# A change to a kernel

A Trainium2 kernel in raw Bass. Each change is traced through the code before it is run; then its result is given, and at the end why.

## The inputs

From the reference program:

~~~python
D_MODEL = 1024
BATCH = 1
SEQ = 256
DEPTH = 2
DEC_BATCH = 1
DEC_SEQ = 32
PAST_LEN = 256
CHUNK = 64
Q_BLOCK = 128
A_HEADS = 8
A_KV_HEADS = 2
A_HEAD_DIM = 64
IDX_HEADS = 8
IDX_DIM = 64
TOPK_MAX = 256
B_HEADS = 4
B_KEY_DIM = 128
B_VAL_DIM = 128
CONV_WIDTH = 4
D_FF = 2816
N_EXPERTS = 8
TOP_K = 2
D_FF_EXPERT = 3584
LN_EPS = 1e-5
RMS_EPS = 1e-6
DEEPNORM_ALPHA = (2 * DEPTH) ** 0.25
DEEPNORM_BETA = (8 * DEPTH) ** -0.25
A_Q = A_HEADS * A_HEAD_DIM
A_KV = A_KV_HEADS * A_HEAD_DIM
B_QK = B_HEADS * B_KEY_DIM
B_V = B_HEADS * B_VAL_DIM
B_CONV_CH = 2 * B_QK + B_V
SPLIT_WIDTHS = (A_Q, A_KV, A_KV, IDX_HEADS * IDX_DIM, IDX_DIM, IDX_HEADS,
                B_CONV_CH, B_HEADS, B_HEADS, B_V, 2 * D_MODEL)
SPLIT_POINTS = tuple(int(s) for s in np.cumsum(SPLIT_WIDTHS)[:-1])
D_IN = int(sum(SPLIT_WIDTHS))
N_DENSE = (DEPTH + 1) // 2
N_MOE = DEPTH // 2
ALIBI_SLOPES = tuple(2.0 ** (-8.0 * (h + 1) / A_HEADS) for h in range(A_HEADS))
~~~

The reference program's inputs, by name, type and shape:

~~~text
x_prompt: float32 [1, 256, 1024]
x_sample: float32 [1, 32, 1024]
cache_k: float32 [2, 1, 256, 2, 64]
cache_v: float32 [2, 1, 256, 2, 64]
cache_idx_k: float32 [2, 1, 256, 64]
state_conv: float32 [2, 1, 3, 1536]
state_gdn: float32 [2, 1, 4, 128, 128]
ln_in_g: float32 [1024]
ln_in_b: float32 [1024]
w_in: float32 [2, 1024, 5456]
conv_w: float32 [2, 4, 1536]
a_log: float32 [2, 4]
dt_bias: float32 [2, 4]
gnorm_g: float32 [2, 128]
w_oa: float32 [2, 512, 1024]
w_ob: float32 [2, 512, 1024]
w_out: float32 [2, 1024, 1024]
ln1_g: float32 [2, 1024]
ln1_b: float32 [2, 1024]
ln2_g: float32 [2, 1024]
ln2_b: float32 [2, 1024]
ffn_w1: float32 [1, 1024, 2816]
ffn_w3: float32 [1, 1024, 2816]
ffn_w2: float32 [1, 2816, 1024]
moe_router: float32 [1, 1024, 8]
moe_w1: float32 [1, 8, 1024, 3584]
moe_w3: float32 [1, 8, 1024, 3584]
moe_w2: float32 [1, 8, 3584, 1024]
~~~

## The kernel

This version passes the check below. Parts that the changes do not touch are left out, as marked.

~~~python
from contextlib import ExitStack
import concourse.bass as bass
from concourse import mybir
F32 = mybir.dt.float32
F32R = mybir.dt.float32r
I32 = mybir.dt.int32
U32 = mybir.dt.uint32
ALU = mybir.AluOpType
ACT = mybir.ActivationFunctionType
AX = mybir.AxisListType
P = 128
D = 1024
KD = D // P
SEQ, DEC, PAST = 256, 32, 256
T = SEQ + DEC
TILES = [(0, 128), (128, 128), (256, DEC)]
NT = len(TILES)
DEPTH = 2
CHUNK = 64
A_HEADS, A_KV, HD = 8, 2, 64
IH = 8
B_HEADS, BD = 4, 128
CW = 4
CCH = 3 * B_HEADS * BD
CT = CCH // P
D_FF, D_FFE, NE = 2816, 3584, 8
# ... lines 27 to 40 left out
K_SMP = SEQ + PAST
# ... lines 42 to 45 left out
CI = (CW - 1) + SEQ + (CW - 1) + DEC
CO = CI - (CW - 1)
# ... lines 48 to 51 left out
RING, SLOT = 6, 2048
WS = 3
AHEAD = WS - 1
CAP = 128
ROUNDS = -(-T // CAP)
def program(nc, A, OUT, upto=99):
    ctx = ExitStack()
    with ctx:
# ... lines 60 to 64 left out
        ring = sb("ring", [P, RING * SLOT])
# ... lines 66 to 69 left out
        mv = sb("mv", [P, NT, 2])
# ... lines 71 to 80 left out
        before = sb("before", [P, P])
# ... lines 82 to 85 left out
        wsm = sb("wsm", [P, NT, 16])
        sel = sb("sel", [P, 8, 8])
        eps = sb("eps", [P, 2])
        def layout(*tensors):
            with ExitStack() as mem:
                return [mem.enter_context(nc.sbuf_tensor(*t)) for t in (t if len(t) == 3 else (*t, F32) for t in tensors)]
# ... lines 92 to 100 stand in the diff
            ("pad", [P, OAB0 - CT * CO - B_HEADS * T - ARENA - A_HEADS * P - 2 * NT * (PAST + DEC) - 4 * P]), ("oaT", [P, 4, T]), ("obT", [P, 4, T]))
        wh, wl, oabh, oabl, mTh, mTl, mo_ = layout(
            ("wh", [P, WS, SLOT], F32R), ("wl", [P, WS, SLOT], F32R),
            ("oabh", [P, 8, T], F32R), ("oabl", [P, 8, T], F32R),
            ("mTh", [P, KD, T], F32R), ("mTl", [P, KD, T], F32R), ("mo_", [P, 2, 2 * T]))
        GATE0 = CT * CO + B_HEADS * T + ARENA
        assert 2 * WS * SLOT + 4 * KD * T + 4 * T <= GATE0 and GATE0 + 2 * KD * T <= OAB0
        _, tanhs = layout(("under", [P, GATE0]), ("tanhs", [P, 2 * KD, T]))
        DSM0 = GATE0 + 2 * KD * T
        _, dsm = layout(("below_small", [P, DSM0]), ("dsm", [P, OAB0 - DSM0]))
        _, hTh, hTl, slT, gfull, gTh, gTl = layout(
            ("parts", [P, 2 * WS * SLOT]), ("hTh", [P, KD, T], F32R), ("hTl", [P, KD, T], F32R),
            ("slT", [P, 2, T]), ("gfull", [P, 2, T]),
            ("gTh", [P, D_FF // P, T], F32R), ("gTl", [P, D_FF // P, T], F32R))
        assert 2 * WS * SLOT + (2 * KD + 4 + D_FF // P + 8) * T <= SHARED - 2 * D
        _, yT = layout(("splits", [P, 2 * WS * SLOT]), ("yT", [P, KD, T]))
        _, xgh, xgl, gEh, gEl, htok, htokh, oh, ohT, yh, yl, experts = layout(
            ("weights", [P, 2 * WS * SLOT]), ("xgh", [P, KD, CAP], F32R), ("xgl", [P, KD, CAP], F32R),
            ("gEh", [P, D_FFE // P, CAP], F32R), ("gEl", [P, D_FFE // P, CAP], F32R), ("htok", [P, NT, D]),
            ("htokh", [P, NT, D], F32R), ("oh", [P, NT, CAP], F32R), ("ohT", [P, NT, P], F32R),
            ("yh", [P, D], F32R), ("yl", [P, D], F32R), ("experts", [P, 1800]))
        _, htokl = layout(("above", [P, 2 * WS * SLOT + 2 * KD * CAP + 2 * (D_FFE // P) * CAP]), ("htokl", [P, NT, D], F32R))
        _, gb_all = layout(("below", [P, SHARED - 2 * D]), ("gb", [P, 2, D]))
# ... lines 124 to 128 left out
        class Area:
            def __init__(self, where=None):
                self.at, self.where = 0, arena if where is None else where
            def __call__(self, *dims):
                n = 1
                for d in dims:
                    n *= d
                v = self.where[:, self.at:self.at + n]
                self.at += n
                assert self.at <= self.where.shape[1], (self.at, self.where.shape)
                if len(dims) == 2:
                    v = v.rearrange("p (a b) -> p a b", a=dims[0])
                if len(dims) == 3:
                    v = v.rearrange("p (a b c) -> p a b c", a=dims[0], b=dims[1])
                return v
        ar = Area()
# ... lines 145 to 160 left out
        RELU0 = ar.at
# ... lines 162 to 178 left out
        ar.at = STORED0
# ... lines 180 to 255 left out
        first = {}
        for l in range(DEPTH):
            first["project", l] = project_units(l)
            first["gate", l] = merge_units(l)
            first["merge", l] = first["gate", l] + N_GATE
            if l == 0:
                first["mlp", l] = len(units)
                for j in range(N_FFN):
                    unit(mlp_loads(first["mlp", 0], j, A["ffn_w1"][0], A["ffn_w3"][0], A["ffn_w2"][0], D_FF))
        moe0 = first["moe"] = len(units)
        for j in range(N_EXP):
            unit(moe_loads(moe0, j, A["moe_w1"][0, 0], A["moe_w3"][0, 0], A["moe_w2"][0, 0]))
        assert N_EXP % RING == 0
        slot_full = [sem(f"slot_full{s}") for s in range(RING)]
        unit_used = sem("unit_used")
# ... lines 271 to 277 left out
        def load_units(sp, used, most=RING):
            hi = min(used + most, len(units))
            lo, loaded[0] = loaded[0], hi
            for n in range(lo, hi):
                if n >= RING:
                    sp.wait_ge(unit_used, n - RING + 1)
                for dst, src in units[n]:
                    sp.dma_start(dst, src).then_inc(slot_full[n % RING], 16)
        def have(pe, n, experts=0):
            pe.wait_ge(slot_full[n % RING], experts * PER_EXPERT + full_at[n])
        class Release:
            def __init__(self):
                self.due = None
            def mm(self, *a, **k):
                ins = nc.tensor.matmul(*a, **k)
                if self.due:
                    ins.then_inc(self.due, 1)
                    self.due = None
                return ins
        rel = Release()
        hi_ready, split_free = sem("hi_ready"), sem("split_free")
        def split_index(n):
            return sum(1 for m in range(n) if is_split(m))
        def is_split(m):
            return m >= moe0 or any(first[w, l] <= m < first[w, l] + c
                                    for w, l, c in (("merge", 0, N_MERGE), ("merge", 1, N_MERGE), ("mlp", 0, N_FFN)))
        def split_high(act, n, experts=0):
            k = split_index(n)
            have(act, n, experts)
            if k >= WS:
                act.wait_ge(split_free, k - WS + 1 + N_EXP * experts)
            s = (n % RING) * SLOT
            nc.scalar.activation(wh[:, k % WS, :], ring[:, s:s + SLOT], ACT.Copy).then_inc(hi_ready, 1)
        def split_low(dve, n, experts=0):
            k = split_index(n)
            dve.wait_ge(hi_ready, k + 1 + N_EXP * experts)
            s = (n % RING) * SLOT
            nc.vector.tensor_tensor(wl[:, k % WS, :], ring[:, s:s + SLOT], wh[:, k % WS, :].bitcast(F32), ALU.subtract
                                    ).then_inc(unit_used, 1)
        def halves(n, dims):
            k = split_index(n) % WS
            return [w[:, k, :].rearrange("p (a b) -> p a b", a=dims[0]) for w in (wh, wl)]
        def have_split(pe, n, experts=0):
            pe.wait_ge(unit_used, n + 1 + N_EXP * experts)
        def product(out, terms):
            for k, (a, b) in enumerate(terms):
                for q, (x, y) in enumerate(((a[0], b[0]), (a[0], b[1]), (a[1], b[0]))):
                    ins = rel.mm(out, x, y, start=(k == 0 and q == 0), stop=(k == len(terms) - 1 and q == 2))
            return ins
        x_high, x_low = sem("x_high"), sem("x_low")
        def inputs_high(act, at, pairs):
            for j, (x, h, _) in enumerate(pairs):
                nc.scalar.activation(h, x, ACT.Copy).then_inc(x_high, 1)
        def inputs_low(dve, at, pairs):
            for j, (x, h, l) in enumerate(pairs):
                dve.wait_ge(x_high, at + j + 1)
                nc.vector.tensor_tensor(l, x, h.bitcast(F32), ALU.subtract).then_inc(x_low, 1)
# ... lines 335 to 355 left out
        lnrow = arena[0:80, 0:P]
        with nc.Block() as block:
            @block.sync
            def _(sp):
# ... lines 360 to 364 left out
                for j, v in enumerate(vec):
                    sp.dma_start(arena[KD * j:KD * j + KD, 0:P], v.rearrange("(k p) -> k p", p=P)).then_inc(ln_in, 16)
# ... lines 367 to 391 left out
        def masks(pool):
# ... lines 393 to 412 left out
            for i in range(2):
                for half in range(2):
                    k0 = (2 * i + half + 1) * CHUNK
# ... lines 416 to 448 left out
        def norm(call, j, g_vec=None, b_vec=None, final=False):
            gb = gb_all
            with nc.Block() as block:
# ... lines 452 to 465 left out
                def _(dve):
# ... lines 467 to 474 left out
                    nc.vector.tensor_scalar(rstd[:], mv[:, :, 1], LN_EPS, None, ALU.add).then_inc(var_ready, 1)
# ... lines 476 to 511 left out
        y_done, xs_ready, xsq_ready, xsum_done = sem("y_done"), sem("xs_ready"), sem("xsq_ready"), sem("xsum_done")
# ... lines 513 to 518 left out
        def sum_products(pe, q, m):
            S, Q = SUMB[q]
            pe.wait_ge(xs_ready, KD * q + m + 1)
            rel.mm(ps[S][:, 0:T], ones[:], hT[:, m, :], start=(m == 0), stop=(m == KD - 1))
            pe.wait_ge(xsq_ready, KD * q + m + 1)
            if m == 0 and q == 1:
                pe.wait_ge(xs_ready, KD * q + Q + 1)
            rel.mm(ps[Q][:, 0:T], ones[:], sqx[m % 2], start=(m == 0), stop=(m == KD - 1)).then_inc(xsum_done, 1)
        def new_stream(dve, q, m, bank, factor):
            dve.wait_ge(y_done, KD * q + m + 1)
            nc.vector.scalar_tensor_tensor(out=hT[:, m, :], in0=hT[:, m, :], scalar=factor, in1=ps[bank][:, 0:T],
                                           op0=ALU.mult, op1=ALU.add).then_inc(xs_ready, 1)
        def stream_square(act, q, m):
            act.wait_ge(xs_ready, KD * q + m + 1)
# ... lines 533 to 547 left out
        def centred(pool, q):
            pool.wait_ge(nst_ready, 2 * q + 2)
            for k in range(XC_DVE, KD):
                nc.gpsimd.tensor_tensor(hT[:, k, :], hT[:, k, :], mean, ALU.subtract).then_inc(xc_ready, 1)
# ... lines 552 to 568 left out
        def gate_products(pe, l, z0, z1):
            for z in range(z0, z1):
# ... lines 571 to 578 left out
                if k == KD - 1:
# ... lines 580 to 583 left out
                    else:
                        ins.then_inc(unit_used, 1)
        def gates_out(act, l, q0, q1):
            for q in range(q0, q1):
                if q < 2 * KD - 1:
                    act.wait_ge(gate_done, (2 * KD - 1) * l + q + 1)
                else:
                    act.wait_ge(unit_used, first["gate", l] + N_GATE)
# ... lines 592 to 608 left out
        H4 = B_HEADS
        GTRI0 = RELU0
        sq = arena[:, 0:2 * H4 * CO].rearrange("p (h t) -> p h t", h=2 * H4)
        gtri = [arena[:, GTRI0 + H4 * BD * i:GTRI0 + H4 * BD * (i + 1)].rearrange("p (h t) -> p h t", h=H4) for i in range(NT)]
# ... lines 613 to 633 left out
        def front(l):
            u0 = first["project", l]
# ... lines 636 to 653 left out
            with nc.Block() as block:
# ... lines 655 to 674 left out
                def _(pool):
# ... lines 676 to 690 left out
                    nc.gpsimd.tensor_copy(distr[:], ndist[:]).then_inc(pen_ready, 1)
                    pool.wait_ge(silu_ready, CT * l + H4)
                    nc.gpsimd.tensor_tensor(sq[:, 0:H4, :], cT[:, 0:H4, :], cT[:, 0:H4, :], ALU.mult).then_inc(sq_ready, 1)
                    pool.wait_ge(silu_ready, CT * l + 2 * H4)
                    nc.gpsimd.tensor_tensor(sq[:, H4:2 * H4, :], cT[:, H4:2 * H4, :], cT[:, H4:2 * H4, :], ALU.mult).then_inc(sq_ready, 1)
# ... lines 696 to 701 left out
                def _(pe):
# ... lines 703 to 786 left out
                    def logits_sample():
# ... lines 788 to 792 left out
                        for j in range(2):
                            b = logit_bank(2, j)[:, 0:SMAX]
                            nc.tensor.matmul(b, slopes4[0:DEC, j, :], distr[0:DEC, 2, :], start=False, stop=False)
                            nc.tensor.matmul(b, identr4[0:DEC, :], away[0:DEC, 2, :], start=False, stop=True).then_inc(lg_done, 1)
# ... lines 797 to 891 left out
                    for i, (t0, n) in enumerate(TILES):
                        k0 = t0 if i < 2 else K_SMP
                        nc.tensor.transpose(ps[5][0:n, P * i:P * i + P], kT[:, k0:k0 + n], ident[:])
                    for i, (t0, n) in enumerate(TILES):
                        k0 = t0 if i < 2 else K_SMP
# ... lines 897 to 943 left out
                def _(act):
# ... lines 945 to 977 left out
                    def silu(j):
                        act.wait_ge(conv_ready, CT * l + j + 1)
                        nc.scalar.activation(cT[:, j, :], cT[:, j, :], ACT.Silu).then_inc(silu_ready, 1)
# ... lines 981 to 1090 left out
                def _(dve):
# ... lines 1092 to 1144 left out
                    def choose(i):
# ... lines 1146 to 1167 left out
                        nc.vector.tensor_scalar(away[0:n, i, 0:s], sc, TAKEN, -1e30, ALU.not_equal, ALU.mult).then_inc(away_ready, 1)
# ... lines 1169 to 1229 left out
                    for j in range(7, CT):
# ... lines 1231 to 1233 left out
                    nc.vector.tensor_copy(sst[0:8, :], ps[6][0:8, 0:CO]).then_inc(sums_read, 1)
# ... lines 1235 to 1243 left out
        PREP = ["grow", "KK", "ktok", "MdT", "QKT", "MoT", "P2", "vtok", "P2T", "X1", "P4", "P4T", "X2", "P8", "X3", "X3T",
                "B", "BT", "Y1", "B2", "TT", "u", "wT"]
# ... lines 1246 to 1250 left out
        prep_done, prep_dve, prep_act = sem("prep_done"), sem("prep_dve"), sem("prep_act")
        ln_ready, bias_ready, fac_ready = sem("ln_ready"), sem("bias_ready"), sem("fac_ready")
        low_ready, up_ready, eg_ready, qd_ready = sem("low_ready"), sem("up_ready"), sem("eg_ready"), sem("qd_ready")
        n_ready, mo_ready, x_ready, qz_ready = sem("n_ready"), sem("mo_ready"), sem("x_ready"), sem("qz_ready")
        ws_done, vnew_ready, o1_ready, ds_done, s_ready = (sem("ws_done"), sem("vnew_ready"), sem("o1_ready"), sem("ds_done"),
                                                          sem("s_ready"))
# ... lines 1257 to 1290 stand in the diff
            NQ = len(SEQS)
            def at_round(r, i):
                return (l * NR + RN[r]) * NT + i + 1
            def evac_of(r, i):
                if r in BY_DVE:
                    return prep_dve, (l * len(DV) + DV.index(r)) * NT + i + 1
# ... lines 1297 to 1314 left out
            with nc.Block() as block:
                @block.sync
                def _(sp):
                    sp.dma_start(state[:, 1, :, :], A["state_gdn"][l, 0].rearrange("h k v -> k h v")).then_inc(st_in, 16)
                    sp.dma_start(gn[:, 0:1], A["gnorm_g"][l].rearrange("(p a) -> p a", a=1)).then_inc(dl_in, 16)
                    load_units(sp, first["gate", l] + N_GATE - 2)
                    sp.wait_ge(s_ready, NQ * (l + 1))
                    sp.dma_start(OUT["new_gdn_p"][l, 0].rearrange("h k v -> k h v"), state[:, 0, :, :]).then_inc(new_stored, 16)
                    sp.dma_start(OUT["new_gdn_s"][l, 0].rearrange("h k v -> k h v"), state[:, 1, :, :]).then_inc(new_stored, 16)
                    load_units(sp, first["gate", l] + N_GATE)
                    sp.wait_ge(new_stored, 160 * (l + 1))
                @block.gpsimd
                def _(pool):
                    G = nc.gpsimd
                    for i in range(NT):
                        ins = G.memset(tl[i]["QKT"], 0.0)
                    ins.then_inc(qz_ready, 1)
                    for i, (t0, n) in enumerate(TILES):
                        d = tl[i]
                        pool.wait_ge(n_ready, sb_ + i + 1)
                        G.tensor_tensor(d["Mo"][0:n], d["E"][0:n], off16[0:n, 0:n].unsqueeze(1).to_broadcast([n, H4, n]), ALU.mult
                                        ).then_inc(mo_ready, 1)
                    for i, (t0, n) in enumerate(TILES):
                        q0 = min(n, CHUNK)
                        v = tl[i]["wq"][:, :, q0:q0 + n]
                        pool.wait_ge(eg_ready, sb_ + i + 1)
                        G.tensor_tensor(v, v, cT[:, 0:H4, CCOL[i]:CCOL[i] + n], ALU.mult).then_inc(qd_ready, 1)
                @block.tensor
                def _(pe):
# ... lines 1344 to 1373 left out
                        return nc.tensor.matmul(v4(b, P, n)[:, h, :], ones[0:n, :], tl[i]["gtri"][0:n, h, :], start=True, stop=True)
                    def w_turned(i, n, h, b):
                        return nc.tensor.matmul(v4(b, BD, n)[:, h, :], tl[i]["kbG"][0:n, h, :], tl[i]["TT"][0:n, h, :],
                                                start=True, stop=True)
# ... lines 1378 to 1420 left out
                    def decayed(q):
# ... lines 1422 to 1426 left out
                        else:
                            pe.wait_ge(s_ready, NQ * l + (0, 0, 1, 3, 4)[q])
                        if q == 2:
                            pe.wait_ge(vnew_ready, NQ * l + 2)
                            pe.wait_ge(o1_ready, (NQ - 1) * l + 1)
                        if q >= 3:
                            pe.wait_ge(o1_ready, (NQ - 1) * l + q - 1)
# ... lines 1434 to 1437 left out
                            ins = nc.tensor.matmul(a_bank(q)[0:2 * n, BD * h:BD * h + BD], tl[i]["wq"][:, h, cols], state[:, s, h, :],
                                                   start=True, stop=True)
                        ins.then_inc(ws_done, 1)
                    def gained(q):
                        i, n, R, Q, cols, s, ch = step_of(q)
                        pe.wait_ge(vnew_ready, NQ * l + (2, 1, 3, 4, 5)[q])
                        need("u", 2)
                        need("wT", 2)
                        if q >= 2:
                            pe.wait_ge(s_ready, NQ * l + q)
                        for h in range(H4):
                            ins = nc.tensor.matmul(c_bank(q)[:, BD * h:BD * h + BD], tl[i]["kt"][R, h, :], tl[i]["vnew"][R, h, :],
                                                   start=True, stop=True)
                        ins.then_inc(ds_done, 1)
                    def inside(i):
# ... lines 1453 to 1456 left out
                        if i == 1:
                            pe.wait_ge(o1_ready, (NQ - 1) * l + 3)
                        pe.wait_ge(vnew_ready, NQ * l + (3, 5, 2)[i])
# ... lines 1460 to 1489 left out
                            ins = nc.tensor.transpose(v4(ps[O_BANK[i]], BD, n)[:, h, :], tl[i]["on"][rows_, h, :], ident[rows_, rows_])
                        ins.then_inc(ot_done, 1)
                @block.scalar
                def _(act):
                    c = chain(act, "act")
                    out = [0]
                    def gates_to(z):
                        q = min(z // KD, 2 * KD)
                        gates_out(act, l, out[0], q)
                        out[0] = q
# ... lines 1500 to 1507 left out
                    for i, (t0, n) in enumerate(TILES):
                        q0 = min(n, CHUNK)
                        act.wait_ge(prep_dve, evac_of("grow", i)[1])
                        nc.scalar.activation(tl[i]["wq"][:, :, q0:q0 + n], v4(bank("grow", i), P, n), ACT.Exp).then_inc(eg_ready, 1)
                        for h in range(H4):
                            ins = nc.scalar.activation(tl[i]["E"][0:n, h, :], tl[i]["E"][0:n, h, :], ACT.Exp, bias=bE[0:n, i, h:h + 1])
                        ins.then_inc(low_ready, 1)
                    for i, (t0, n) in enumerate(TILES):
                        for h in range(H4):
                            ins = nc.scalar.activation(tl[i]["ET"][0:n, h, :], tl[i]["ET"][0:n, h, :], ACT.Exp, bias=nG[0:n, i, h:h + 1])
                        ins.then_inc(up_ready, 1)
                    def copies(r, dst):
                        for i, (t0, n) in enumerate(TILES):
                            act.wait_ge(prep_done, at_round(r, i))
                            if r == "wT":
                                nq = min(n, CHUNK)
                                for a in range(0, n, nq):
                                    x = 3 * nq if a else 0
                                    ins = nc.scalar.activation(tl[i]["wq"][:, :, x:x + nq], v4(bank(r, i), BD, n)[:, :, a:a + nq],
                                                               ACT.Copy, scale=-1.0)
                                ins.then_inc(prep_act, 1)
                            else:
                                nc.scalar.activation(tl[i][dst][0:n], v4(bank(r, i), n, BD if r == "u" else n), ACT.Copy
                                                     ).then_inc(prep_act, 1)
                    for r in AC:
                        if RN[r] >= 3:
                            gates_to(filled_after(PREP[RN[r] - 2]))
                        copies(r, {"P2": "P", "P2T": "PT", "X3T": "XT"}.get(r, r))
                    def o1(q):
                        i, n, R, Q, cols, s, ch = step_of(q)
                        act.wait_ge(ws_done, (NQ - 1) * l + (1, 0, 2, 3, 4)[q])
                        nc.scalar.activation(tl[i]["o"][Q], v4(a_bank(q), P, BD)[Q], ACT.Copy).then_inc(o1_ready, 1)
                    def squares(i, k):
# ... lines 1541 to 1543 left out
                        for h in range(H4):
                            ins = nc.scalar.activation(osq[rows_, h, :], tl[i]["o"][rows_, h, :], ACT.Square,
                                                       accum_out=rr[rows_, i, h:h + 1])
                        ins.then_inc(ssq_ready, 1)
                    gates_to(FILLED)
                    o1(0)
                    gates_to(FILLED + 2 * STEP_FILL)
                    o1(2)
                    gates_to(FILLED + 4 * STEP_FILL)
                    squares(2, 1)
                    o1(3)
                    gates_to(FILLED + 6 * STEP_FILL)
                    act.wait_ge(ssq_ready, 2 * l + 1)
# ... lines 1557 to 1565 stand in the diff
                def _(dve):
                    c = chain(dve, "dve")
                    V = nc.vector
                    c(V.memset(rr, 1.0))
                    c(V.memset(ssw, 1.0))
                    def allh(m, n):
                        return m[0:n, 0:n].unsqueeze(1).to_broadcast([n, H4, n])
                    def scaled(dst, src, n, f):
                        return V.tensor_tensor(dst[0:n], v4(src, n, BD), f.unsqueeze(2).to_broadcast([n, H4, BD]), ALU.mult)
                    for i, (t0, n) in enumerate(TILES):
                        d = tl[i]
                        dve.wait_ge(prep_done, at_round("grow", i))
                        gr = v4(bank("grow", i), n, n)
                        V.scalar_tensor_tensor(out=d["E"][0:n], in0=gr, scalar=-1.0, in1=allh(negL, n), op0=ALU.mult, op1=ALU.add)
                        V.tensor_tensor(d["ET"][0:n], gr, allh(negU, n), ALU.add).then_inc(prep_dve, 1)
                        if i == 0:
                            dve.wait_ge(ln_ready, l + 1)
                            c.link(V.tensor_tensor(bE, nrm16[:, :, 8:12], nrm16[:, :, 4:8], ALU.subtract))
                            V.tensor_tensor(bE, bE, lb, ALU.subtract).then_inc(bias_ready, 1)
                    dve.wait_ge(fac_ready, l + 1)
                    c.link(V.tensor_tensor(vbf, rqk[:, :, 4:8], beta, ALU.mult))
                    c.link(V.tensor_scalar(sq_, rqk[:, :, 0:4], BD ** -0.5, None, ALU.mult))
# ... lines 1588 to 1592 left out
                    c.link(V.tensor_scalar(s2, s2, 1.0 / BD, None, ALU.mult))
                    for i, (t0, n) in enumerate(TILES):
                        d = tl[i]
                        dve.wait_ge(prep_done, at_round("KK", i))
                        dve.wait_ge(low_ready, sb_ + i + 1)
                        V.scalar_tensor_tensor(out=d["E"][0:n], in0=v4(bank("KK", i), n, n), scalar=-1.0, in1=d["E"][0:n],
                                               op0=ALU.mult, op1=ALU.mult).then_inc(n_ready, 1)
                        dve.wait_ge(n_ready, sb_ + i + 1)
                        V.tensor_tensor(d["Md"][0:n], d["E"][0:n], allh(d16, n), ALU.mult).then_inc(prep_dve, 1)
                    for i, (t0, n) in enumerate(TILES):
                        d = tl[i]
                        dve.wait_ge(prep_done, at_round("ktok", i))
                        scaled(d["kbG"], bank("ktok", i), n, kbGf[0:n, i, :])
                        scaled(d["kt"], bank("ktok", i), n, eT[0:n, i, :]).then_inc(prep_dve, 1)
                    dve.wait_ge(qz_ready, l + 1)
                    for i, (t0, n) in enumerate(TILES):
                        d = tl[i]
# ... lines 1610 to 1612 left out
                        for a in range(0, n, nq):
                            R = slice(a, a + nq)
                            x = 0 if a else nq
                            ins = V.tensor_tensor(d["QKT"][R, :, x:x + nq], qk[R, :, R], d["ET"][R, :, R], ALU.mult)
                        ins.then_inc(prep_dve, 1)
                    for i, (t0, n) in enumerate(TILES):
                        d = tl[i]
                        dve.wait_ge(prep_act, evac_of("MoT", i)[1])
                        V.tensor_tensor(d["X"][0:n], d["MdT"][0:n], allh(ident, n), ALU.add).then_inc(x_ready, 1)
                    for i, (t0, n) in enumerate(TILES):
                        dve.wait_ge(prep_done, at_round("vtok", i))
                        scaled(tl[i]["vb"], bank("vtok", i), n, vbf[0:n, i, :]).then_inc(prep_dve, 1)
# ... lines 1625 to 1634 left out
                    def vnew(q):
# ... lines 1636 to 1638 left out
                        if q == 1:
                            ins = V.tensor_copy(d["vnew"][R], d["u"][R])
                        else:
                            dve.wait_ge(ws_done, (NQ - 1) * l + (1, 0, 2, 3, 4)[q])
                            ins = V.tensor_tensor(d["vnew"][R], v4(a_bank(q), P, BD)[R], d["u"][R], ALU.add)
                        ins.then_inc(vnew_ready, 1)
                    def grown(q, k):
                        i, n, R, Q, cols, s, ch = step_of(q)
                        dve.wait_ge(ds_done, NQ * l + k)
                        dve.wait_ge(ws_done, (NQ - 1) * l + (1, 1, 2, 3, 4)[q])
                        if q == 1:
                            ins = V.tensor_copy(state[:, 0, :, :], v4(c_bank(q), P, BD))
                        else:
                            if q >= 2:
                                dve.wait_ge(s_ready, NQ * l + q)
                            for h in range(H4):
                                ins = V.scalar_tensor_tensor(out=state[:, s, h, :], in0=state[:, s, h, :], scalar=eg[:, 4 * ch + h:4 * ch + h + 1],
                                                             in1=c_bank(q)[:, BD * h:BD * h + BD], op0=ALU.mult, op1=ALU.add)
                        ins.then_inc(s_ready, 1)
                    def joined(i, k, q):
# ... lines 1659 to 1661 left out
                        dve.wait_ge(o1_ready, (NQ - 1) * l + q)
                        if i == 0:
                            dve.wait_ge(oz_ready, l + 1)
                        ins = V.tensor_tensor(tl[i]["o"][rows_], tl[i]["o"][rows_], v4(ps[O_BANK[i]], P, BD)[rows_], ALU.add)
                        ins.then_inc(o_ready, 1)
                    V.memset(tl[0]["o"][CHUNK:2 * CHUNK], 0.0).then_inc(oz_ready, 1)
                    vnew(1)
                    vnew(0)
# ... lines 1670 to 1672 left out
                    vnew(2)
                    grown(2, 3)
                    joined(0, 2, 2)
                    vnew(3)
                    grown(3, 4)
                    vnew(4)
# ... lines 1679 to 1681 left out
                    c.link(V.tensor_tensor(osq, tl[1]["o"], tl[1]["o"], ALU.mult))
                    c.link(V.tensor_reduce(rr[:, 1, :], osq, AX.X, ALU.add))
                    c.link(V.tensor_tensor(rr, rr, s2, ALU.mult))
                    V.tensor_scalar(rr, rr, RMS_EPS, None, ALU.add).then_inc(rms_ready, 1)
                    grown(4, 5)
                    dve.wait_ge(rn_ready, l + 1)
                    c.link(V.tensor_tensor(rr, rr, ssw, ALU.mult))
                    for i in (1, 2, 0):
                        n = TILES[i][1]
# ... lines 1691 to 1696 stand in the diff
                        dve.wait_ge(ot_done, sb_ + k + 1)
                        ob, nq = v4(ps[O_BANK[i]], BD, n), min(n, CHUNK)
                        for a in range(0, n, nq):
                            x = (a + nq) % n
                            ins = V.scalar_tensor_tensor(out=obT[:, :, t0 + a:t0 + a + nq], in0=ob[:, :, x:x + nq], scalar=gn[:, 0:1],
                                                         in1=zT[:, :, t0 + a:t0 + a + nq], op0=ALU.mult, op1=ALU.mult)
                        ins.then_inc(ob_ready, 1)
                    keep(c, "dve")
        m_full, m_hi = sem("m_full"), sem("m_hi")
        mg_done, mg_read, m_ready, mo_done, mo_added = (sem("mg_done"), sem("mg_read"),
# ... lines 1707 to 1713 stand in the diff
                @block.sync
                def _(sp):
                    load_units(sp, u0 + N_MERGE)
                @block.tensor
                def _(pe):
                    for j in range(KD // 2):
                        n = u0 + j
                        w = halves(n, (8, 256))
                        have_split(pe, n)
                        if j >= 2:
                            pe.wait_ge(mg_read, KD * l + 2 * (j - 1))
                        for g in range(2):
                            if j == 0:
                                pe.wait_ge(x_low, at + g + 1)
                            for c in range(2):
                                product(ps[4 * (j % 2) + 2 * g + c][:, 0:T],
# ... lines 1730 to 1762 stand in the diff
                            stream_square(act, q, 2 * j - KD)
                            stream_square(act, q, 2 * j - KD + 1)
                        if j == N_MERGE - AHEAD:
                            nc.scalar.activation(std[:, 0:1], std[:, 0:1], ACT.Sqrt)
                        for c in range(2 if j < KD // 2 else 0):
                            act.wait_ge(m_full, KD * l + 2 * j + c + 1)
# ... lines 1769 to 1777 stand in the diff
                        for c in range(2):
                            if j:
                                dve.wait_ge(m_ready, KD * l + 2 * j + c - 1)
                            for g in range(2):
                                dve.wait_ge(mg_done, 4 * (4 * l + j) + 2 * g + c + 1)
                                ins = nc.vector.scalar_tensor_tensor(out=mo_[:, c, T * g:T * g + T], in0=tanhs[:, (4 * j + 2 * g + c + KD) % (2 * KD), :],
                                                                     scalar=1.0, in1=ps[4 * (j % 2) + 2 * g + c][:, 0:T],
                                                                     op0=ALU.add, op1=ALU.mult)
                            ins.then_inc(mg_read, 1)
                            dve.wait_ge(mg_read, KD * l + 2 * j + c + 1)
                            nc.vector.tensor_tensor(mo_[:, c, 0:T], mo_[:, c, 0:T], mo_[:, c, T:2 * T], ALU.add
                                                    ).then_inc(m_full, 1)
                        for c in range(2):
                            m = 2 * j + c
                            dve.wait_ge(m_hi, KD * l + m + 1)
                            nc.vector.tensor_tensor(mTl[:, m, :], mo_[:, c, 0:T], mTh[:, m, :].bitcast(F32), ALU.subtract
                                                    ).then_inc(m_ready, 1)
                    for j in range(4):
                        split_low(dve, u0 + 4 + AHEAD + j)
# ... lines 1797 to 1802 left out
        def dense_mlp():
            n0 = first["mlp", 0]
            with nc.Block() as block:
# ... lines 1806 to 1809 left out
                def _(pool):
                    centred(pool, 0)
                    for k in range(XC_DVE, KD):
                        pool.wait_ge(h_ready, k + 1)
                        pool.wait_ge(hf_ready, k + 1)
                        nc.gpsimd.tensor_tensor(hTl[:, k, :], hT[:, k, :], hTh[:, k, :].bitcast(F32), ALU.subtract
                                                ).then_inc(hl_pool, 1)
                @block.tensor
                def _(pe):
                    w0 = [halves(n0 + u, (8, 256)) for u in range(2)]
                    have_split(pe, n0 + 1)
                    for k in range(KD):
                        pe.wait_ge(h_ready, k + 1)
                        for u in range(2):
                            for c in range(2):
                                for z in range(2):
                                    rel.mm(ps[2 * u + c][:, 0:T], w0[u][z][:, k, P * c:P * c + P], hTh[:, k, :],
# ... lines 1827 to 1851 left out
                    for j in range(FCH // 2):
# ... lines 1853 to 1857 left out
                        for m, q in ([(m, q) for m in range(KD) for q in range(2)] if end
# ... lines 1859 to 1864 left out
                            if f == FCH - 1:
                                ins.then_inc(y_done, 1)
# ... lines 1867 to 1960 left out
        def moe():
            iu = itmp
            with nc.Block() as block:
                def up_unit(pe, i, u):
# ... lines 1965 to 1979 left out
                    else:
                        ins.then_inc(split_free, 1)
# ... lines 1982 to 1986 left out
                def down_units(pe, i, ahead):
                    for j in range(EDOWN):
# ... lines 1989 to 1998 left out
                        ins.then_inc(split_free, 1)
# ... lines 2000 to 2060 left out
                def hidden_out(act, i):
                    act.wait_ge(split_free, split_index(moe0) + N_EXP * (i + 1))
# ... lines 2063 to 2085 left out
                def expert_vector(dve, i, u, on):
# ... lines 2087 to 2098 left out
                    if q == 3 and 1 <= g <= EGRP:
                        dve.wait_ge(e_high, EGRP * i + g)
                        nc.vector.tensor_tensor(gEl[:, 4 * g - 4:4 * g, :], turned_view(g - 1), gEh[:, 4 * g - 4:4 * g, :].bitcast(F32),
                                                ALU.subtract).then_inc(e_ready, 1)
# ... lines 2103 to 2123 left out
                def expert_loads(sp, i, e, lo):
                    for j in range(lo, N_EXP):
                        sp.wait_ge(unit_used, moe0 + N_EXP * i + j - RING + 1)
# ... lines 2127 to 2154 left out
                def _(pe):
# ... lines 2156 to 2186 left out
                    for e in range(NE):
                        on = e < NE - 1
# ... lines 2189 to 2243 left out
                def _(dve):
# ... lines 2245 to 2265 left out
                    V.tensor_tensor(rw[:, :, 0:1], rtop[:, :, 1:2], rtop[:, :, 0:1], ALU.subtract).then_inc(rt_top, 1)
# ... lines 2267 to 2364 left out
~~~

## The check

Each version is built for the chip and then run in the instruction-level simulator with its race detector on. The run must end, and the outputs must be finite and agree with the reference within bounds. A version can fail by a data race, a semaphore race, a deadlock, NaN or inf, wrong values, a read of memory that it has not written, or a refusal by the build. The simulator fills memory that was never written with NaN and refuses most reads of bytes that still belong to an earlier tile. The race detector takes semaphore waits and drains, with what follows from them, as order. Queue order serves between TensorE's matmuls and transposes, except in the row-tile case below; on another engine it does not order a compute instruction's write after an earlier compute instruction's read, whatever the distance. It also counts as data races, when nothing orders them, two engines on one PSUM bank and 32-partition quadrant, reads included; two matmuls from different row tiles of one tiling mode into one bank and quadrant; and two Pool instructions in which different Q7 cores both read or both write the same 16 partitions, the cores being counted from each operand's start partition. A wait on an engine's compute instruction covers its earlier compute instructions. Most reads of SBUF or PSUM bytes last written under another tensor's name are refused, padding included.

## Change 1, to the kernel above

~~~diff
--- before.py
+++ after.py
@@ -92,9 +92,8 @@
         SHARED = (nc.sbuf_usable_end - nc.sbuf_base) // 4 - 64
         ARENA = 20000
         OAB0 = SHARED - 2 * 4 * T
-        cT, zT, arena, slopes, distr, identr, away, slopes4, identr4, _, oaT, obT = layout(
-            ("cT", [P, CT, CO]),
-            ("zT", [P, B_HEADS, T]), ("arena", [P, ARENA]),
+        cT, arena, zT, slopes, distr, identr, away, slopes4, identr4, _, oaT, obT = layout(
+            ("cT", [P, CT, CO]), ("arena", [P, ARENA]), ("zT", [P, B_HEADS, T]),
             ("slopes", [P, A_HEADS, P], F32R),
             ("distr", [P, NT, PAST + DEC], F32R), ("identr", [P, P], F32R),
             ("away", [P, NT, PAST + DEC], F32R), ("slopes4", [P, 2, P], F32R), ("identr4", [P, P], F32R),
@@ -1257,34 +1256,35 @@
         o2_done, o_ready, ssq_ready, rms_ready, rn_ready = (sem("o2_done"), sem("o_ready"), sem("ssq_ready"), sem("rms_ready"),
                                                             sem("rn_ready"))
         oz_ready, on_ready, ot_done, ob_ready = sem("oz_ready"), sem("on_ready"), sem("ot_done"), sem("ob_ready")
-        da1, da2 = Area(arena[:, 0:RELU0]), Area(arena[:, RELU0:ARENA])
+        MERGE0 = 2 * WS * SLOT + 16 * T - CT * CO
+        da1, dag, da2 = Area(arena[:, 0:GTRI0]), Area(arena[:, GTRI0:GTRI0 + NT * H4 * BD]), Area(arena[:, GTRI0 + NT * H4 * BD:MERGE0])
+        da3 = Area(arena[:, MERGE0:ARENA])
         tl = [{} for _ in range(NT)]
         def give(area, i, w, *names):
             v = area(H4, w)
             for x in names:
                 tl[i][x] = v[:, :, 0:BD if x in ("vnew", "u", "on", "o", "kbG", "kt", "vb") else TILES[i][1]]
         for i in range(NT):
-            assert da2.at + RELU0 == GTRI0 + H4 * BD * i
-            give(da2, i, BD, "gtri", "PT", "P8", "B2", "on")
-        for i in range(NT):
             n = TILES[i][1]
-            give(da1, i, BD, "Md", "P4T", "XT", "vnew")
+            give(dag, i, BD, "gtri", "Md", "P4T", "XT", "vnew")
             give(da1, i, n, "Mo", "X", "TT")
             give(da1, i, BD, "MdT", "u")
-            give(da1, i, BD, "P", "BT", "o")
-            give(da1, i, n, "E", "MoT")
-            give(da2, i, n, "ET", "P4", "B")
-            give(da2 if i < 2 else da1, i, BD, "kbG")
-            give(da2, i, BD, "kt")
+            give(da1 if i < 2 else da2, i, n, "E", "MoT")
+            give(da1, i, n, "ET", "P4", "B")
+            give(da1, i, BD, "kbG")
             tl[i]["QKT"] = da2(H4, n if i < 2 else 2 * n)
-            tl[i]["wq"] = da2(H4, 2 * n)
-            give(da1 if i < 2 else da2, i, BD, "vb")
-        osq = da1(H4, BD)
-        state = da1(2, H4 * BD).rearrange("p s (h v) -> p s h v", h=H4)
+            tl[i]["wq"] = da1(H4, 2 * n)
+            give(da1, i, BD, "vb")
+            give(da3, i, BD, "PT", "P8", "B2", "on")
+            give(da3, i, BD, "P", "BT", "o")
+            give(da3, i, BD, "kt")
+        osq = da3(H4, BD)
+        state = da3(2, H4 * BD).rearrange("p s (h v) -> p s h v", h=H4)
         SEQS = [(2, 0, 1, 4), (0, 0, 0, 0), (0, 64, 0, 1), (1, 0, 0, 2), (1, 64, 0, 3)]
         FILL = {"grow": 8, "KK": 6, "ktok": 8, "MdT": 8, "QKT": 4, "MoT": 4, "P2": 2, "vtok": 2, "P2T": 2, "X1": 3, "P4": 2, "P4T": 2,
                 "X2": 3, "P8": 2, "X3": 3, "X3T": 3, "B": 3, "BT": 2, "Y1": 3, "B2": 2, "TT": 3, "u": 3, "wT": 3}
         STEP_FILL = 4
+        merge_inputs = [(oaT[:], oabh[:, 0:4, :], oabl[:, 0:4, :]), (obT[:], oabh[:, 4:8, :], oabl[:, 4:8, :])]
         def delta(l):
             NR = len(PREP)
             sb_ = l * NT
@@ -1557,9 +1557,14 @@
                     squares(0, 2)
                     o1(4)
                     gates_to(FILLED + 7 * STEP_FILL)
+                    act.wait_ge(ds_done, NQ * (l + 1))
+                    inputs_high(act, 0, merge_inputs[0:1])
                     act.wait_ge(rms_ready, l + 1)
                     c.link(nc.scalar.activation(rr, rr, ACT.Ln))
                     nc.scalar.activation(rr, rr, ACT.Exp, scale=-0.5).then_inc(rn_ready, 1)
+                    split_high(act, first["merge", l])
+                    gates_to(KD * (2 * KD - 1))
+                    split_high(act, first["merge", l] + 1)
                     gates_to(2 * KD * KD)
                     keep(c, "act")
                 @block.vector
@@ -1691,6 +1696,8 @@
                         rows_ = slice(0, n) if i < 2 else slice(n, 2 * n)
                         f = rr[rows_, i, :].unsqueeze(2).to_broadcast([n, H4, BD])
                         V.tensor_tensor(tl[i]["on"][rows_], tl[i]["o"][rows_], f, ALU.mult).then_inc(on_ready, 1)
+                    inputs_low(dve, 2 * l, merge_inputs[0:1])
+                    split_low(dve, first["merge", l])
                     dve.wait_ge(dl_in, 16 * (l + 1))
                     for k, i in enumerate((1, 2, 0)):
                         t0, n = TILES[i]
@@ -1707,7 +1714,6 @@
                                                                  sem("m_ready"), sem("mo_done"), sem("mo_added"))
         def merge(l):
             u0 = first["merge", l]
-            inputs = [(oaT[:], oabh[:, 0:4, :], oabl[:, 0:4, :]), (obT[:], oabh[:, 4:8, :], oabl[:, 4:8, :])]
             at = (0, 2)[l]
             q = (0, 2)[l]
             with nc.Block() as block:
@@ -1730,33 +1736,39 @@
                                         [([v[:, 4 * g + k, P * c:P * c + P] for v in w], [v[:, 4 * g + k, :] for v in (oabh, oabl)])
                                          for k in range(4)]).then_inc(mg_done, 1)
                         rel.due = split_free
-                    pe.wait_ge(mg_read, KD * (l + 1))
-                    for m in range(KD):
-                        n = u0 + 4 + m // 2
+                    def out_product(m, k0, k1):
+                        w = halves(u0 + 4 + m // 2, (8, 256))
                         c = P * (m % 2)
-                        w = halves(n, (8, 256))
-                        if m % 2 == 0:
-                            have_split(pe, n)
-                        if m >= 4:
-                            pe.wait_ge(xs_ready, KD * q + m - 3)
-                        for k in range(KD):
+                        for k in range(k0, k1):
                             if m == 0:
                                 pe.wait_ge(m_ready, KD * l + k + 1)
                             for z, (x, y) in enumerate(((w[0], mTh), (w[1], mTh), (w[0], mTl))):
                                 ins = rel.mm(ps[m % 4][:, 0:T], x[:, k, c:c + P], y[:, k, :], start=(k == 0 and z == 0),
                                              stop=(k == KD - 1 and z == 2))
-                        ins.then_inc(y_done, 1)
+                        if k1 == KD:
+                            ins.then_inc(y_done, 1)
+                    pe.wait_ge(mg_read, KD * l + 6)
+                    have_split(pe, u0 + 4)
+                    for k0, k1 in ((0, 6), (6, KD)):
+                        for m in range(2):
+                            out_product(m, k0, k1)
+                    rel.due = split_free
+                    pe.wait_ge(mg_read, KD * (l + 1))
+                    for m in range(2, KD):
+                        if m % 2 == 0:
+                            have_split(pe, u0 + 4 + m // 2)
+                        if m >= 4:
+                            pe.wait_ge(xs_ready, KD * q + m - 3)
+                        out_product(m, 0, KD)
                         if m % 2:
                             rel.due = split_free
-                        if m:
-                            sum_products(pe, q, m - 1)
+                        if m == 2:
+                            sum_products(pe, q, 0)
+                        sum_products(pe, q, m - 1)
                     sum_products(pe, q, KD - 1)
                 @block.scalar
                 def _(act):
-                    inputs_high(act, at, inputs[0:1])
-                    split_high(act, u0)
-                    inputs_high(act, at + 1, inputs[1:])
-                    split_high(act, u0 + 1)
+                    inputs_high(act, at + 1, merge_inputs[1:])
                     for j in range(N_MERGE):
                         split_high(act, u0 + j + AHEAD)
                         if j >= KD // 2:
@@ -1769,9 +1781,7 @@
                             nc.scalar.activation(mTh[:, 2 * j + c, :], mo_[:, c, 0:T], ACT.Copy).then_inc(m_hi, 1)
                 @block.vector
                 def _(dve):
-                    inputs_low(dve, at, inputs[0:1])
-                    split_low(dve, u0)
-                    inputs_low(dve, at + 1, inputs[1:])
+                    inputs_low(dve, at + 1, merge_inputs[1:])
                     split_low(dve, u0 + 1)
                     for j in range(KD // 2):
                         split_low(dve, u0 + j + AHEAD)
~~~

### Trace

1. Hunks in order.
- Layout: `zT` and `arena` swap places.
- Delta areas: now `da1`, `dag`, `da2` and `da3`, with `MERGE0` added. `merge_inputs` becomes shared.
- Delta scalar: a `ds_done` wait, `inputs_high`, two `split_high` calls, and `gates_to(KD * (2 * KD - 1))`.
- Delta vector: `inputs_low` and one `split_low`, which increments `unit_used`.
- Merge: the old `inputs` is removed.
- Merge PE: `out_product` splits the first two outputs over banks 0 and 1. The `split_free`, `y_done` and sum order changes.
- Merge scalar and vector: the moved pieces are removed.

2. Addresses in words. CO=291 and T=288, so cT is 0..3492, arena 3492..23492 and zT 23492..24644. GATE0 is still 24644. wh is 0..6144, wl 6144..12288, oabh 12288..14592, oabl 14592..16896, and mTh starts at 16896. MERGE0 = 12288+4608-3492 = 13404, which is absolute 16896. So `da3` starts exactly where oabl ends. zT lies above mo_ (which ends at 22656) and below tanhs, so it is clear of every merge input buffer.

3. Space. `da3` holds 3·1536+512+1024 = 6144 of 6596. `dag` holds 3·512 = 1536, exactly full, and the gtri views keep their addresses GTRI0+512i. `da1` needs 4096+4096+2048 = 10240. `da2` needs 128+512+512+256 = 1408. These ask for RELU0 between 10240 and 10460. The allocations ahead of `RELU0 = ar.at`, which fix its value, are left out. The old layout bounds it to 9984..10656, and the placing of E[2] in `da2` fits such a value. No fault is shown here.

4. New alias gtri/Md. Is gtri still read when Md is written? Md is written after `dve.wait_ge(prep_done, at_round("KK", i))`. PE completes matmuls in program order, and the grow round, which reads gtri, precedes KK. The alias is sound.

5. Early oabh write, first half: absolute 12288..13440, or arena 8796..9948. In `da1` this is tile 2: the tail of u, ET, kbG, wq and part of vb. Act waits for `ds_done` at NQ*(l+1). Every decayed and gained product is then complete. u[2] was read by `vnew(0)`, whose increment the gained product waited for. QKT and vnew of tile 2 lie in `da2` and `dag`, outside the range. Safe.

6. Early oabl write: arena 11100..12252, over vnew and QKT. DVE issues it after the `on` products, and those follow the `joined` calls, which depend on the inside products having been read from PSUM. PE's last reads of QKT are therefore over; those of vnew in the gained products are over too, since `inputs_low` waits for an `x_high` increment that Act issues after its `ds_done` wait. wh slots 0 and 1 cover cT and arena 0..604, and wl slot 0 covers arena 2652..4700. Their readers (among them prep products, pool's product into wq, decayed, and DVE's `vnew` steps, whose increments the gained products wait for) precede the last `ds_done`. `on`, `o`, osq and state are in `da3`, untouched.

7. x_high and x_low: `inputs_low(dve, 2 * l, ...)` agrees with at=(0,2)[l], and the second pair uses at+1. PE waits for at+1 and at+2. The counts agree.

8. Merge PE. `mg_read` ≥ KD*l+6 means j=2 was read, so banks 0..3 are free. m=0 and m=1 accumulate in separate banks over k 0..5, then 6..7, each with one start and one stop. m_ready 7 and 8 are waited for only in the second m=0 part, before m=1 uses them. Banks 4..7 are guarded by `mg_read` at KD*(l+1) before the sums.

9. Cycle check in merge. The release of u0+3 rides on the first out matmul. The release of u0+4 rides on the first m=2 matmul, which needs split u0+5, and that needs only the release of u0+2, given at j=3. Act at j=5 splits u0+7 after the u0+4 release. Its square of m=2 needs sum 0, now issued after m=2. `y_done` for m=0 and 1 comes before xs_ready is needed at m=4. No cycle appears.

10. Loads for the early splits. SP's first `load_units` reaches merge unit 3, and merge unit 0 needs `unit_used` ≥ first merge - 5. Act has already drained many gates, so `have` in `split_high` can be met.

11. Who else counts on `unit_used`? `split_low` ends in `.then_inc(unit_used, 1)`. In delta, PE still increments the same semaphore: the last gate product ends in `ins.then_inc(unit_used, 1)`. In `gates_out`, for q = 15, Act waits `unit_used` ≥ `first["gate", l] + N_GATE`. Call that value M (equal to first merge). Before the change, only PE's releases took the count to M inside delta. Now DVE adds one for merge unit 0 in the same block.

12. Is the DVE increment ordered after PE's last gate increment? `split_low` waits for hi_ready from `split_high(act, first["merge", l])`. Act issues that before `gates_to(KD * (2 * KD - 1))` and `gates_to(2 * KD * KD)`. The FILL values sum to 81. With FILLED = 81, `gates_to(FILLED + 7 * STEP_FILL)` is z=109, q=13, so Act has seen outputs 0..12 only. Outputs 13..15 remain. The latest other PE results DVE has waited for are ds_done and the inside products behind `joined`. `ot_done` is waited for only afterwards.

13. Can PE's last 19 products come before the last inside product? The PE lines that place them are left out. Act drains them after the `rms_ready` work both before and after the change, which suits a fill placed between inside(1) and the turned `on`. In that order, with the count at M-1, the DVE increment makes M while the q=15 product is still running. Act's wait then passes on the wrong increment.

14. Consequences. Act would read the q=15 bank while PE writes it. SP's second `load_units` waits M-1 for merge unit 4. It could be met by DVE's increment before gate unit M-2 is released, overwriting a ring slot in use. No printed line orders the two incrementing engines: `wait_ge` counts and does not name a producer.

15. Weighing. Layout, lifetimes and the reordered merge products close on printed lines, apart from RELU0. The open fault is `unit_used`, incremented by DVE and PE in one block with threshold waits on it. The forecast is a semaphore race at the last gate wait or the ring reload, with the PSUM and ring data races as its consequence. The reservation is the unprinted position of PE's last gate products: were they all ahead of the final inside product, the order would hold.

Verdict before the run: it fails with a semaphore race (chance of passing: 35 in 100).

### Result

The version failed with a semaphore race.

~~~text
SemaphoreRace: DVE (I-2628) increments semaphore 106:unit_used from 21 to 22 and is not ordered after SP (I-1543)'s wait for it >= 21, which can be met by PE (I-2217) (incremented it to 21) and also by this update: on hardware the wait may pass after either.
~~~

## Trying a fix

Steps 11 to 14 found it: DVE's `split_low` raises `unit_used` from 21 to 22 beside PE's gate releases, unordered after SP's wait for 21. A repair can order that increment after PE's last gate release; DVE's tail, after every transpose is read, adds least deadlock risk.

~~~diff
--- before.py
+++ after.py
@@ -1698,5 +1698,4 @@
                         V.tensor_tensor(tl[i]["on"][rows_], tl[i]["o"][rows_], f, ALU.mult).then_inc(on_ready, 1)
                     inputs_low(dve, 2 * l, merge_inputs[0:1])
-                    split_low(dve, first["merge", l])
                     dve.wait_ge(dl_in, 16 * (l + 1))
                     for k, i in enumerate((1, 2, 0)):
@@ -1709,4 +1708,6 @@
                                                          in1=zT[:, :, t0 + a:t0 + a + nq], op0=ALU.mult, op1=ALU.mult)
                         ins.then_inc(ob_ready, 1)
+                    dve.wait_ge(unit_used, first["merge", l])
+                    split_low(dve, first["merge", l])
                     keep(c, "dve")
         m_full, m_hi = sem("m_full"), sem("m_hi")
~~~

The wait for `first["merge", l]` counts every gate release, so DVE's increment comes after all increments that SP's reload waits and Act's last gate wait count. Counts stay the same. The new risk is a deadlock, yet PE's last gates need Act's drains, and those need only `rn_ready`-side work that DVE has finished. A lifetime fault in the new areas that the race hid is the larger risk. Chance of passing: 77 in 100.

The patched version passed the check.

The run confirms that the order in the patched version is enough for the check; it was not run on a chip. It cures the fault: the count now follows the gate releases. The early low split gives up its place before the transposes' evacuation, and no run tested that move alone. The forecast's "those need only `rn_ready`-side work" guesses at left-out lines and is false: `split_high(act, first["merge", l])`, ahead of the drains of outputs 13 and 14, also needs a ring load. The later `split_high(act, first["merge", l] + 1)` stands ahead of the drain of output 15 alone, which comes after PE's last gate product.

## Why change 1 failed

For a wait for at least a count, an uncounted increment that could meet it is safe only when it is ordered after the wait or after the increments that the wait counted. The message gives the first way, and the second, by which the patch works, is how such waits behave. Before the change, merge's `split_low` calls came in a later block, and in the printed lines of delta only PE raised `unit_used`.

A chip is likely harmed (not run): if DVE counts before PE's release, SP may overwrite a ring slot that PE still reads.

The trace in hindsight. The forecast was right. Steps 11, 12 and 14 decided it. The result settles step 15's choice of site: the reported pair is the ring reload. Step 14's M-1 fits the reported wait if M is 22, which is likely but rests on unprinted unit counts. Act's early pass in step 13 was not reported, and that step rests on left-out PE lines.

Step 6 is not established for layer 1, and is likely false there: "wh slots 0 and 1 cover cT and arena 0..604" is worked out only for layer 0, where `split_index` is 0. In layer 1 the index is likely 8 + N_FFN. N_FFN is not printed, but three 1024 x 2816 matrices in units of 128 x 2048 words would make it 33, which gives index 41 and slots 2 and 0. Step 3's doubt on RELU0 is settled by the patched version, which keeps that layout and passes.

To carry over. When work that ends in an increment moves into an earlier block, list every other engine that increments the same semaphore there and every threshold waited for. The moved increment must be ordered after each wait that it could meet, or after the increments which that wait counts.
